# A change to a kernel

A Trainium2 kernel in raw Bass. Each change is traced through the code before it is run; then its result is given, and at the end why.

## The inputs

From the reference program:

~~~python
D_MODEL = 1024
BATCH = 1
SEQ = 512
DEPTH = 2
GRID_W = 64
CTX_LEN = 256
N_EVEN = (DEPTH + 1) // 2
N_ODD = DEPTH // 2
HEAD_DIM = 64
BLK = 128
POOL_WINDOWS = (2, 4, 8, 16)
POOL_GROUPS = 4
POOL_CH = D_MODEL // 2
POOL_GC = POOL_CH // POOL_GROUPS
B_HEADS = (D_MODEL // 2) // HEAD_DIM
B_KV = B_HEADS // 4
WINDOW = 128
AB_IN = POOL_CH + (B_HEADS + 2 * B_KV) * HEAD_DIM
C_HEADS = D_MODEL // HEAD_DIM
C_KV = C_HEADS // 4
C_IN = (C_HEADS + 2 * C_KV) * HEAD_DIM
D_FF = (8 * D_MODEL // 3) // 128 * 128
ROPE_BASE = 10000.0
EPS = 1e-6
NEG = -1e30
kernel_name = "hybrid_pool_window_global_convffn_dit"
_drawn_inputs = setup_inputs
def setup_inputs(seed: int = 0) -> dict:
    key = jax.random.key(seed)
    ks = jax.random.split(key, 24)
    f32 = jnp.float32
    D = D_MODEL
    def nrm(k, shape, s):
        return jax.random.normal(k, shape, f32) * s
    return {
        "x": nrm(ks[0], (BATCH, SEQ, D), 1.0),
        "c": nrm(ks[1], (BATCH, D), 1.0),
        "ctx": nrm(ks[2], (BATCH, CTX_LEN, D), 1.0),
        "c_ctx": nrm(ks[3], (D,), 1.0),
        "ada_w": nrm(ks[4], (DEPTH, D, 6 * D), 0.5 * D ** -0.5),
        "ada_b": nrm(ks[5], (DEPTH, 6 * D), 0.02),
        "mix_pre_g": 1.0 + nrm(ks[6], (DEPTH, D), 0.02),
        "mix_post_g": 1.0 + nrm(ks[7], (DEPTH, D), 0.02),
        "ffn_pre_g": 1.0 + nrm(ks[8], (DEPTH, D), 0.02),
        "ffn_post_g": 1.0 + nrm(ks[9], (DEPTH, D), 0.02),
        "ab_w_in": nrm(ks[10], (N_EVEN, D, AB_IN), D ** -0.5),
        "ab_w_out": nrm(ks[11], (N_EVEN, POOL_CH + B_HEADS * HEAD_DIM, D), D ** -0.5),
        "pool_w": nrm(ks[12], (N_EVEN, POOL_GROUPS, POOL_GC, POOL_GC), POOL_GC ** -0.5),
        "pool_scale": 1.0 + nrm(ks[13], (N_EVEN, POOL_CH), 0.1),
        "sink_logit": nrm(ks[14], (N_EVEN, B_KV, B_HEADS // B_KV), 0.5),
        "c_w_qkv": nrm(ks[15], (N_ODD, D, C_IN), D ** -0.5),
        "c_w_out": nrm(ks[16], (N_ODD, C_HEADS * HEAD_DIM, D), D ** -0.5),
        "c_q_g": 1.0 + nrm(ks[17], (N_ODD, HEAD_DIM), 0.02),
        "c_k_g": 1.0 + nrm(ks[18], (N_ODD, HEAD_DIM), 0.02),
        "ffn_w_up": nrm(ks[19], (DEPTH, D, 2 * D_FF), D ** -0.5),
        "ffn_conv_w": nrm(ks[20], (DEPTH, 3, 2 * D_FF), 3 ** -0.5),
        "ffn_conv_b": nrm(ks[21], (DEPTH, 2 * D_FF), 0.02),
        "ffn_w_down": nrm(ks[22], (DEPTH, D_FF, D), D_FF ** -0.5),
    }
def setup_inputs(seed=0):
    import zlib
    import numpy as np
    out = dict(_drawn_inputs(seed))
    spreads = {}
    factors = {'mix_pre_g': 7.853,
     'mix_post_g': 6.608,
     'ffn_pre_g': 5.258,
     'ffn_post_g': 7.096,
     'sink_logit': 8.0,
     'c_q_g': 8.0,
     'c_k_g': 8.0,
     'ffn_conv_b': 5.403}
    for name, (base, spread) in spreads.items():
        noise = np.random.default_rng([zlib.crc32(name.encode()), seed]).standard_normal(out[name].shape)
        drawn = base * np.exp(spread * noise) if base else spread * noise
        out[name] = __import__('jax').numpy.asarray(drawn.astype(out[name].dtype))
    for name, factor in factors.items():
        out[name] = (out[name] * factor).astype(out[name].dtype)
    return out
~~~

## The kernel

This version passes the check below. Parts that the changes do not touch are left out, as marked.

~~~python
from contextlib import ExitStack
import concourse.bass as bass
from concourse import mybir
F32 = mybir.dt.float32
F32R = mybir.dt.float32r
BF16 = mybir.dt.bfloat16
ALU = mybir.AluOpType
ACT = mybir.ActivationFunctionType
AX_X = mybir.AxisListType.X
P = 128
BANK = 512
D = 1024
KC = D // P
SEQ, CTX = 512, 256
LAT_T, CTX_T = SEQ // P, CTX // P
ALL_T = LAT_T + CTX_T
TOK = SEQ + CTX
# ... lines 18 to 24 left out
C_HEADS, C_KV = 16, 4
DFF = (8 * D // 3) // 128 * 128
FT = DFF // P
# ... lines 28 to 35 left out
FIRST_UNIT = {}
_n = 0
for _k, _v in UNITS.items():
    FIRST_UNIT[_k] = _n
# ... lines 40 to 50 left out
def attention_groups(l):
    ctx = [LAT_T, LAT_T + 1]
    if l == 1:
        return [(j, n, list(range(ALL_T)), {}) for n in range(LAT_T) for j in range(C_KV)]
    out = []
    for n in range(LAT_T):
# ... lines 57 to 64 stand in the diff
    for p in range(ADA0_PAIRS):
        at.setdefault(4 * (p // 3) + p % 3, []).append(("A", p, 0))
    slot = max(at) + 1
    at[slot] = [("P", 0, 0)]
    for n, (half, what) in enumerate((h, w) for w in "ZU" for h in range(2)):
        at[slot + 1 + 2 * n] = [(what, half, 0)]
        at[slot + 2 + 2 * n] = [(what.lower(), half, 0)]
    return at, slot + 9
def fill_steps(l):
    if l == 0:
        at, slot = fill_ada()
# ... lines 76 to 85 left out
    for n in range(OUT_DONE[1]):
        first = 3 * (C_KV * n + 5) + 2
# ... lines 88 to 93 left out
def attention_steps(groups, order, fill):
# ... lines 95 to 102 left out
    for g in range(len(groups) + 1):
        n = len(groups[g - 1][2]) if g else 0
        at = {c * slots // n: c for c in range(n)}
        slot = 0
# ... lines 107 to 132 left out
def hybrid_backbone_kernel(nc, x_in, c, ctx_in, c_ctx, ada_w, ada_b, mix_pre_g, mix_post_g, ffn_pre_g,
# ... lines 134 to 137 left out
    with es:
# ... lines 139 to 157 left out
        w_hi = keep("w_hi", [P, 4, 1024], F32R)
        w_lo = keep("w_lo", [P, 4, 1024], F32R)
# ... lines 160 to 170 left out
        gate_rows = keep("gate_rows", [P, D])
# ... lines 172 to 177 left out
        select = keep("select", [P, 64])
        select_v = keep("select_v", [P, 2, 32])
# ... lines 180 to 203 left out
        beside_up = ada_memory("up", conv_at + 3 * 4 * TOK, [gate_at, gate_at + KB4, split_at + 3 * KB4, split_at + 7 * KB4],
# ... lines 205 to 260 left out
        act_g, a = sb("act_g", [P, FT, TOK], F32, region)
# ... lines 262 to 270 left out
        g_hi, b = sb("g_hi", [P, 3, TOK], F32R, b)
        g_lo, b = sb("g_lo", [P, 3, TOK], F32R, b)
# ... lines 273 to 275 left out
        ps = es.enter_context(nc.psum_tensor("ps", [P, 8, BANK], F32))
        psf = ps[:, :, :].rearrange("p b n -> p (b n)")
        def bank(n, width=BANK):
            return psf[:, n * BANK:n * BANK + width]
        def sem(name):
            return es.enter_context(nc.semaphore(name))
# ... lines 282 to 288 left out
        lo_split = sem("w_lo_split")
# ... lines 290 to 292 left out
        def s(name):
            if name not in sems:
                sems[name] = sem(name)
            return sems[name]
        def norm_base(tag, what):
            tags = ("mix0", "ffn0", "mix1", "ffn1")
            before = tags[:tags.index(tag)]
# ... lines 300 to 311 left out
        def after_phase(eng, n):
            for k in ("pe", "act", "dve", "pool"):
                eng.wait_ge(closed[k], n)
        def unit_slot(phase, u):
            return u % RINGS[phase[:-1]]
        def load_unit(sp, phase, m, src, width, turn=0, per_turn=0):
            n = FIRST_UNIT[phase] + m
            if n >= RAW:
                sp.wait_ge(lo_split, turn * per_turn + (n - RAW + 1))
# ... lines 321 to 341 left out
        def out_split_lo(pool, l, u):
            n = FIRST_UNIT[f"out{l}"] + u
            pool.wait_ge(hi_split, n + 1)
            nc.gpsimd.tensor_tensor(out_w(l, 1, u), four(raw[:, n % RAW, :]), out_w(l, 0, u).bitcast(F32),
                                    ALU.subtract).then_inc(lo_split, 1)
        def out_half0(pe, l, t, k, acc):
            tt = slice(t * P, (t + 1) * P)
# ... lines 349 to 352 left out
        def split_hi(act, phase, m, width, turn=0, per_turn=0, free=True):
            n = FIRST_UNIT[phase] + m
            act.wait_ge(landed[n % RAW], turn * (16 * per_turn // RAW) + 16 * (n // RAW + 1))
            if free:
                ring = RINGS[phase[:-1]]
                act.wait_ge(used[phase], turn * per_turn + (m - ring + 1))
            nc.scalar.activation(w_hi[:, unit_slot(phase, m), 0:width], raw[:, n % RAW, 0:width],
                                 ACT.Copy).then_inc(hi_split, 1)
        def split_lo(pool, phase, m, width, turn=0, per_turn=0, by=nc.gpsimd):
            n = FIRST_UNIT[phase] + m
            pool.wait_ge(hi_split, turn * per_turn + (n + 1))
            slot = unit_slot(phase, m)
            by.tensor_tensor(w_lo[:, slot, 0:width], raw[:, n % RAW, 0:width],
                                    w_hi[:, slot, 0:width].bitcast(F32), ALU.subtract).then_inc(lo_split, 1)
        def wait_split(pe, phase, m, turn=0, per_turn=0):
            pe.wait_ge(lo_split, turn * per_turn + (FIRST_UNIT[phase] + m + 1))
        def mm3(outp, s_hi, s_lo, m_hi, m_lo, first, last):
            nc.tensor.matmul(outp, s_hi, m_hi, start=first, stop=False, skip_group_check=True)
            nc.tensor.matmul(outp, s_hi, m_lo, start=False, stop=False, skip_group_check=True)
            return nc.tensor.matmul(outp, s_lo, m_hi, start=False, stop=last, skip_group_check=True)
# ... lines 373 to 409 left out
        def setup_vector(dve):
            nc.vector.memset(cstat[:, :, :], 0.0).then_inc(s("setup_dve"), 1)
            nc.vector.memset(minus_half[:, :], -0.5).then_inc(s("setup_dve"), 1)
            nc.vector.memset(select[:, :], 0.0).then_inc(s("setup_dve"), 1)
            nc.vector.memset(gate_rows[:, :], 0.0).then_inc(s("setup_dve"), 1)
            dve.wait_ge(s("setup_dve"), 3)
            nc.vector.memset(select[:, 32:33], 1.0).then_inc(s("setup_dve"), 1)
# ... lines 417 to 438 left out
        START_MACS = 8
# ... lines 440 to 442 left out
        def ada_load(sp, n, mem, l, rows, cols_, turn=0):
            sp.wait_ge(s("ada_mac"), turn * (2 * KC) + (START_MACS + 2 * (n - ADA_RING + 1)))
            sp.dma_start(mem[1][n % ADA_RING][:, :], ada_w[l, rows, cols_]).then_inc(s(f"ada_landed{n % ADA_RING}"), 16)
# ... lines 446 to 455 left out
        def ada_mac(dve, mem, n, k, turn=0):
            acc, slots = mem[0], mem[1]
            if k == 0:
                dve.wait_ge(s("ada_sum"), turn + (2 + n // KC))
            else:
                dve.wait_ge(s("ada_mac"), turn * (2 * KC) + (START_MACS + 2 * n))
            dve.wait_ge(s(f"ada_landed{n % ADA_RING}"), turn * (16 * KC // ADA_RING) + 16 * (n // ADA_RING + 3))
            ada_products(acc, slots[n % ADA_RING][:, :], k)
        def ada_products(acc, w, k):
            for v in range(2):
# ... lines 466 to 471 left out
                op.then_inc(s("ada_mac"), 1)
# ... lines 473 to 675 left out
        def proj_first(pe, l, tag):
            phase, (kind, _, width, _, _) = f"proj{l}", PROJ[l][0]
            def chunk(k):
# ... lines 679 to 681 left out
                slot, c0 = unit_slot(phase, k // 2), (k % 2) * width
# ... lines 683 to 692 left out
        def proj_tensor(pe, l):
# ... lines 694 to 697 left out
            def turn(n):
                _, kind, _, heads, _ = tiles[n]
                blocks = heads if kind == "q" else 2 * heads
                pe.wait_ge(s(f"qk_steps{l}"), base[n + 1])
                if kind == "kv" and l == 0:
                    pe.wait_ge(s(f"k_dup{l}"), n + 1)
                for b in range(tb[n + 1] - tb[n]):
                    nb = tb[n] + b
                    if nb >= 2:
                        pe.wait_ge(s(f"turned_read{l}"), nb - 1)
                    for i in range(4):
                        mm = nc.tensor.transpose(bank(2 + nb % 2)[:, i * P:(i + 1) * P],
                                                 qks_at(l, n)[:, (4 * b + i) * P:(4 * b + i + 1) * P].bitcast(F32), ident[:, :])
                    mm.then_inc(s(f"qk_turned{l}"), 1)
            m = n = 0
            for gi, (kind, _, width, nt, _) in enumerate(PROJ[l]):
                def wv(part, k, c0, w):
                    slot = unit_slot(phase, m + k // 2)
# ... lines 716 to 729 left out
                else:
                    for batch in tile_batches(l, gi, nt):
# ... lines 732 to 737 left out
                        for k in range(KC) if gi or batch != [0] else ():
                            if batch[0] == 0 and k % 2 == 0:
                                wait_split(pe, phase, m + k // 2)
                            for i, t in enumerate(batch):
                                tt = slice(t * P, (t + 1) * P)
# ... lines 743 to 785 left out
        def proj_scalar(act, l, before):
# ... lines 787 to 792 left out
            def read_turned(n):
                _, kind, t, heads, h0 = tiles[n]
                for b in range(tb[n + 1] - tb[n]):
# ... lines 796 to 798 left out
                    tt = slice(t * P, (t + 1) * P)
# ... lines 800 to 927 left out
        def proj_vector(dve, l, before):
# ... lines 929 to 942 left out
            for n, (gi, kind, t, heads, h0) in enumerate(tiles):
# ... lines 944 to 980 left out
                nc.vector.tensor_tensor(a[:, :, 0:half], a[:, :, 0:half], b[:, :, half:HD],
                                        ALU.subtract).then_inc(steps, 1)
# ... lines 983 to 1008 left out
                nc.vector.tensor_tensor(lo, a, hi.bitcast(F32), ALU.subtract).then_inc(steps, 1)
# ... lines 1010 to 1022 left out
        def pool_difference(dve, f):
# ... lines 1024 to 1031 left out
            nc.vector.scalar_tensor_tensor(out=ubuf[:, f, lo:UBUF - PAD], in0=acc[:, lo:UBUF - PAD],
                                           scalar=1.0 / POOL_WINDOWS[f], in1=ubuf[:, f, lo:UBUF - PAD],
                                           op0=ALU.mult, op1=ALU.subtract).then_inc(s("pool_d32"), 1)
        def pool_split(dve, f):
# ... lines 1036 to 1038 left out
            nc.vector.tensor_tensor(d_lo[f % 2], ubuf[:, f, :], d_hi[f % 2].bitcast(F32),
                                    ALU.subtract).then_inc(s("pool_d"), 1)
        def pool_lo(dve, f):
            dve.wait_ge(s("pool_hi"), 2 * f + 2)
            for c0, w in STREAMS:
                nc.vector.scalar_tensor_tensor(out=hT_lo[:, f, c0:c0 + w], in0=bank(4 + 2 * (f % 2), 1024)[:, c0:c0 + w],
                                               scalar=cols[:, 48 + f:49 + f], in1=hT_hi[:, f, c0:c0 + w].bitcast(F32),
                                               op0=ALU.mult, op1=ALU.subtract).then_inc(s("pool_out"), 2)
        def attn_setup(l):
            groups = attention_groups(l)
            first = [0]
# ... lines 1050 to 1083 left out
        def ada0_fold(pe, half):
# ... lines 1085 to 1088 left out
            nc.tensor.matmul(ps[ADA0_ROW:ADA0_ROW + 32, FILL_BANK, :], fold[:, half, :], ada0_part[:, :], start=True, stop=True,
                             skip_group_check=True).then_inc(s("ada0_folded"), 1)
# ... lines 1091 to 1117 left out
        def attn_tensor(pe, l, before):
            groups, steps, first = attn_setup(l)
# ... lines 1120 to 1125 left out
            for kind, g, i in steps:
# ... lines 1127 to 1148 left out
                if kind == "S":
# ... lines 1150 to 1155 left out
                    for part in range(2):
                        for p0, k0, w in pieces:
                            mm = nc.tensor.matmul(sc[:, p0:p0 + w], lhs, k_t[:, part, j, k0:k0 + w],
                                                  start=part == 0 and p0 % BANK == 0, stop=part == 1,
                                                  skip_group_check=True)
# ... lines 1161 to 1174 left out
                elif kind == "V":
# ... lines 1176 to 1181 left out
                    nc.tensor.matmul(bank(O_BANK), vt, pT_hi[:, cg % PT, :], start=i == 0, stop=False,
                                     skip_group_check=True)
# ... lines 1184 to 1187 left out
        def attn_scalar(act, l, before):
            groups, steps, first = attn_setup(l)
            after_phase(act, before)
            for kind, g, i in steps:
# ... lines 1192 to 1221 left out
                elif kind == "O":
                    if g == len(groups) - 1:
                        act.wait_ge(s(f"prob_turned{l}"), first[-1])
                        for m in (4, 5):
                            split_hi(act, f"out{l}", m, 1024, free=False)
                    act.wait_ge(s(f"pv{l}"), first[g + 1])
# ... lines 1228 to 1240 left out
        def attn_vector(dve, l, before):
            groups, steps, first = attn_setup(l)
# ... lines 1243 to 1254 left out
            for kind, g, i in steps:
# ... lines 1256 to 1276 left out
                elif kind == "T":
                    cg = first[g] + i
                    dve.wait_ge(s(f"pT_hi{l}"), cg + 1)
                    nc.vector.tensor_tensor(pT_lo[:, cg % PT, :], bank(4 + cg % 2), pT_hi[:, cg % PT, :].bitcast(F32),
                                            ALU.subtract).then_inc(s(f"pT_lo{l}"), 1)
                elif kind == "O":
                    if g == len(groups) - 1:
                        split_lo(dve, f"out{l}", 4, 1024, by=nc.vector)
                    dve.wait_ge(s(f"pv{l}"), first[g + 1])
# ... lines 1286 to 1297 left out
        def split_output(eng, l, groups, g):
# ... lines 1299 to 1306 left out
            tt = slice(n * P, (n + 1) * P)
            eng.tensor_copy(hT_hi[:, cc, tt], o_tmp[:, g % 2, :, :]).then_inc(s(f"o_split{l}"), 1)
            eng.wait_ge(s(f"o_split{l}"), 2 * g + 1)
            eng.tensor_tensor(hT_lo[:, cc, tt], o_tmp[:, g % 2, :, :], hT_hi[:, cc, tt].bitcast(F32),
                              ALU.subtract).then_inc(s(f"o_split{l}"), 1)
        def attn_pool(pool, l, before):
            groups, steps, first = attn_setup(l)
# ... lines 1314 to 1330 left out
        def gate_tensor(pe, l, tag, sub, halves):
            for i in halves:
# ... lines 1333 to 1336 left out
                nc.tensor.matmul(bank(6 + i % 2), ident[:, row:row + 1].broadcast_to([P, P]),
                                 gate_rows[:, half * BANK:(half + 1) * BANK],
                                 start=True, stop=True, skip_group_check=True).then_inc(s(f"{tag}_gate_mm"), 1)
# ... lines 1340 to 1359 left out
        def post_root(pool, tag, nt, t):
            pool.wait_ge(s(f"{tag}_ysq"), square_at(tag, nt, 1, t) + 1)
            nc.gpsimd.tensor_tensor(ssum[:, 0, t:t + 1], ssum[:, 0, t:t + 1], ssum[:, 1, t:t + 1],
                                    ALU.add).then_inc(s(f"{tag}_yr"), 1)
            pool.wait_ge(s(f"{tag}_yr"), 3 * t + 1)
            nc.gpsimd.tensor_scalar(ssum[:, 0, t:t + 1], ssum[:, 0, t:t + 1], 1.0 / D, EPS, ALU.mult,
                                    ALU.add).then_inc(s(f"{tag}_yr"), 1)
            pool.wait_ge(s(f"{tag}_yr"), 3 * t + 2)
            nc.gpsimd.tensor_tensor(rms[:, t:t + 1], ssum[:, 0, t:t + 1], minus_half[:, 0:1],
                                    ALU.pow).then_inc(s(f"{tag}_yr"), 1)
        def post_pool(pool, tag, nt, then):
            for t in range(nt):
                post_root(pool, tag, nt, t)
# ... lines 1373 to 1376 left out
        def first_halves(nt, t, tag):
            if tag == "mixpost1":
# ... lines 1379 to 1384 stand in the diff
            nc.vector.tensor_tensor(y0_(t), y0_(t), four(gate[:, int(t >= LAT_T), 0:BANK]),
                                    ALU.mult).then_inc(s(f"{tag}_post"), 1)
# ... lines 1387 to 1390 left out
        def post_gate(dve, tag, nt, t, acc, y1):
# ... lines 1392 to 1394 left out
            nc.vector.tensor_tensor(y1, acc, gate[:, int(t >= LAT_T), BANK:D], ALU.mult).then_inc(s(f"{tag}_post"), 1)
# ... lines 1396 to 1416 left out
            return [item for batch in out_batches(l, nt) for item in batch]
        def out_sequence(l, nt):
# ... lines 1419 to 1425 stand in the diff
            for m in range(8):
                half, u = divmod(m, 4)
                if l == 0 and m == 3:
                    after_phase(sp, 4)
# ... lines 1430 to 1438 left out
        def mid_turn(pe, l, j):
            tiles, _, k0, nk = norm_steps(l)[j]
            tag, w = f"ffn{l}", len(tiles) * P
            pe.wait_ge(s("norm_xn"), norm_base(tag, "xn") + tiles[-1] + 1)
            if j >= 3:
                pe.wait_ge(s("norm_split"), norm_base(tag, "split") + 2 * (j - 2))
            for i in range(nk):
                k = k0 + i
                for n, t in enumerate(tiles):
                    mm = nc.tensor.transpose(bank(TURN_BANKS[j % 3])[:, i * w + n * P:i * w + (n + 1) * P],
                                             xn[:, t, k * P:(k + 1) * P], ident[:, :])
            mm.then_inc(s("norm_turned"), 1)
        def mid_wait_split(pe, l, j):
            pe.wait_ge(s("norm_split"), norm_base(f"ffn{l}", "split") + 2 * (j + 1))
        def out_tensor(pe, l, nt):
# ... lines 1454 to 1463 left out
            for n, batch in enumerate(batches):
                last = n == len(batches) - 1
# ... lines 1466 to 1468 left out
                for k in range(KC):
                    for half, t in batch:
# ... lines 1471 to 1475 left out
                        else:
# ... lines 1477 to 1479 left out
                            slot, c0 = unit_slot(phase, m), (k % 2) * BANK
                            tt = slice(t * P, (t + 1) * P)
                            mm = mm3(acc, hT_hi[:, k, tt], hT_lo[:, k, tt], w_hi[:, slot, c0:c0 + BANK],
                                     w_lo[:, slot, c0:c0 + BANK], k == 0, k == KC - 1)
                        if k == KC - 1:
                            mm.then_inc(s(f"{tag}_acc"), 1)
                    if last and k in (1, 3, 5):
# ... lines 1487 to 1496 stand in the diff
            phase = f"up{l}"
            steps = norm_steps(l)
            first = len([g for g in steps if g[0] == MID_TILES[l][0]])
            def product(u, j, i):
                tiles, _, k0, _ = steps[j]
                k, c0, w = k0 + i, tiles[0] * P, len(tiles) * P
                kk = slice(k * P, (k + 1) * P)
                return mm3(bank(2 * u, 1024)[:, c0:c0 + w], w_hi[:, u, kk], w_lo[:, u, kk],
                           hT_hi[:, k, c0:c0 + w], hT_lo[:, k, c0:c0 + w], k == 0 and c0 % BANK == 0, k == KC - 1)
            for j in range(first):
                mid_wait_split(pe, l, j)
                for i in range(steps[j][3]):
                    for u in range(3):
# ... lines 1510 to 1519 stand in the diff
                    if u == 0:
                        mid_wait_split(pe, l, j)
                    for i in range(steps[j][3]):
                        mm = product(u, j, i)
                    if u == 0 and j == first:
                        mid_turn(pe, l, first + 3)
# ... lines 1526 to 1536 left out
        def mid_split(dve, l, j):
            tiles, _, k0, nk = norm_steps(l)[j]
            tag, c0, w = f"ffn{l}", tiles[0] * P, len(tiles) * P
            kk = slice(k0, k0 + nk) if nk > 1 else k0
            h = turned_step(l, j)
            dve.wait_ge(s("norm_h32"), norm_base(tag, "h32") + j + 1)
            nc.vector.tensor_copy(hT_hi[:, kk, c0:c0 + w], h).then_inc(s("norm_split"), 1)
            dve.wait_ge(s("norm_split"), norm_base(tag, "split") + 2 * j + 1)
            nc.vector.tensor_tensor(hT_lo[:, kk, c0:c0 + w], h, hT_hi[:, kk, c0:c0 + w].bitcast(F32),
                                    ALU.subtract).then_inc(s("norm_split"), 1)
        def out_scalar(act, l, nt):
# ... lines 1548 to 1559 left out
            def up_split(m):
                act.wait_ge(s(f"out{l}_w_used"), m + 1)
                split_hi(act, f"up{l}", m, 1024, free=False)
# ... lines 1563 to 1587 left out
            else:
# ... lines 1589 to 1591 left out
                x_square(act, "ffn1", tag, nt, 0)
                x_square(act, "ffn1", tag, nt, 1)
# ... lines 1594 to 1603 stand in the diff
                x_square(act, "ffn1", tag, nt, 2)
                x_square(act, "ffn1", tag, nt, 3)
                for j in range(4, len(norm_steps(l))):
                    mid_shift(act, l, j)
        def out_pool(pool, l, nt):
            tag, then = f"mixpost{l}", f"ffn{l}"
            early, late = MID_TILES[l]
            for t in early:
                post_root(pool, tag, nt, t)
                if t:
                    x_rms(pool, then, t - 1)
            x_rms(pool, then, early[-1])
# ... lines 1616 to 1624 stand in the diff
        def out_vector(dve, l, nt):
            tag, then = f"mixpost{l}", f"ffn{l}"
            split_lo(dve, f"out{l}", 7, 1024, by=nc.vector)
# ... lines 1628 to 1631 left out
            def gated(t):
                post_gate(dve, tag, nt, t, out_acc(l, nt, 1, t), y1(t))
            def added(t):
                post_add(dve, tag, nt, t, y0(t), y1(t))
            if l == 0:
# ... lines 1637 to 1651 left out
                mid_split(dve, l, 5)
                x_normed(dve, then, 4)
                mid_split(dve, l, 6)
                x_normed(dve, then, 5)
                for j in range(7, len(norm_steps(l))):
                    mid_split(dve, l, j)
            else:
# ... lines 1659 to 1675 stand in the diff
                for j in range(4, len(norm_steps(l))):
# ... lines 1677 to 1696 stand in the diff
            if l == 0:
                for half in range(2):
                    nc.tensor.matmul(ps[96:128, 6 + half, :], select[:, 0:32],
                                     rope[:, :, :, :].rearrange("p a t n -> p (a t n)")[:, 0:BANK],
# ... lines 1701 to 1706 stand in the diff
                    acc = bank(2 * (m % 3), 1024)
                    for k in range(KC):
                        kk = slice(k * P, (k + 1) * P)
                        for c0, w in streams:
# ... lines 1711 to 1731 stand in the diff
            T = nt * P
            act.sem_inc(s(f"gated{l}"), 1)
            act.sem_inc(s(f"gelu{l}"), 1)
            def turn(i, last):
                for m in range(TURN):
                    b = m % 2
                    col = i * 3 + (m // 2 + b * FT)
                    act.wait_ge(used[phase], i * TURN + (m + 1))
                    act.wait_ge(s(f"gated{l}") if b else s(f"gelu{l}"), i * 3 + (m // 2 + 1))
                    nc.scalar.activation((conv_a, conv_b)[b][:, 0:T], bank(2 * (m % 3), 1024)[:, 0:T], ACT.Identity,
                                         bias=convb[:, l, bass.ds(col, 1)],
                                         scale=convw[l][:, 1, bass.ds(col, 1)]).then_inc(s(f"center{l}"), 1)
                    if not (last and m >= TURN - 3):
# ... lines 1745 to 1750 stand in the diff
                        nc.scalar.activation(gelu[:, 0:T], conv_a[:, 0:T], ACT.Gelu_apprx_tanh).then_inc(s(f"gelu{l}"), 1)
# ... lines 1752 to 1758 stand in the diff
            with pool.Fori(0, TURNS - 1) as i:
                for m in range(3, 3 + TURN):
                    split_lo(pool, f"up{l}", m, 1024, i, TURN)
            for m in range(3, TURN):
                split_lo(pool, f"up{l}", m + TURN * (TURNS - 1), 1024)
            for m in range(3):
                split_lo(pool, f"down{l}", m, BANK)
            close(pool, "pool")
        def up_vector(dve, l, nt):
            streams = STREAMS[:1 if nt == LAT_T else 2]
# ... lines 1769 to 1783 stand in the diff
                    for c0, w in streams:
                        nc.vector.scalar_tensor_tensor(out=cv[:, c0 + 1:c0 + w], in0=acc[:, c0:c0 + w - 1],
                                                       scalar=convw[l][:, 0, bass.ds(col, 1)], in1=cv[:, c0 + 1:c0 + w],
                                                       op0=ALU.mult, op1=ALU.add).then_inc(s(f"tap0_{l}"), 1)
                    for v, (c0, w) in enumerate(streams):
                        dve.wait_ge(s(f"tap0_{l}"), i * (TURN * ns) + (m * ns + v + 1))
                        op = nc.vector.scalar_tensor_tensor(out=cv[:, c0:c0 + w - 1], in0=acc[:, c0 + 1:c0 + w],
                                                            scalar=convw[l][:, 2, bass.ds(col, 1)], in1=cv[:, c0:c0 + w - 1],
                                                            op0=ALU.mult, op1=ALU.add)
                        if v == ns - 1:
                            op.then_inc(s(f"taps{l}"), 1)
                    if b:
                        dve.wait_ge(s(f"taps{l}"), i * TURN + (m + 4))
# ... lines 1797 to 1811 stand in the diff
            for half in range(2):
                if l == 0 and half:
                    after_phase(sp, 6)
                    ada_small_loads(sp, beside_up, 1, range(6))
                with sp.Fori(0, DTURNS) as i:
# ... lines 1817 to 1833 stand in the diff
                wait_split(pe, phase, half * FT + m, i, 3)
                pe.wait_ge(s(f"g_lo{l}"), i * 3 + (half * FT + m + 1))
            for half in range(2):
# ... lines 1837 to 1848 left out
                if half == 0:
                    ready(DTURNS - 1, 0, half)
                    unit(DTURNS - 1, 0, half, False, False, range(nt)).then_inc(used[phase], 1)
                for t in range(nt):
                    for m in range(1 - half, 3):
                        if t == 0:
                            ready(DTURNS - 1, m, half)
                        mm = unit(DTURNS - 1, m, half, False, m == 2, (t,))
# ... lines 1857 to 1859 left out
                pe.drain().then_inc(used[phase], 3 if half else 1)
            close(pe, "pe")
# ... lines 1862 to 1874 stand in the diff
                with act.Fori(1, DTURNS) as i:
                    for m in range(3):
                        down_split(act, l, nt, half, m, i)
                if half == 0:
                    down_split(act, l, nt, 1, 0, 0)
                for t in range(nt):
                    act.wait_ge(s(f"{tag}_acc"), half * nt + t + 1)
                    if half == 0:
                        first_half_scalar(act, tag, bank(t), y0d[:, t, :])
                    else:
                        square_scalar(act, tag, 1, t, nt, four(bank(t)), sqjd)
                        if l == 0:
                            x_squares(act, "mix1", tag, nt, t)
                if half == 0:
                    for m in range(1, 3):
                        down_split(act, l, nt, 1, m, 0)
                    if nt == ALL_T:
                        gate_scalar(act, tag, (2, 3))
                    for t in range(nt):
                        act.wait_ge(s(f"{tag}_y0"), t + 1)
                        square_scalar(act, tag, 0, t, nt, four(y0d[:, t, :]), sqjd)
# ... lines 1896 to 1920 stand in the diff
            split_activations(1, 0, DTURNS // 2)
            if l == 0:
                ada_columns(dve, 2, 1, range(6), 6)
                ada_gates(dve, beside_up, 2, 96, 12)
            first_half_vector(dve, f"ffnpost{l}", nt, lambda t: four(y0d[:, t, :]))
            split_activations(1, DTURNS // 2, DTURNS)
            post_vector(dve, f"ffnpost{l}", nt, bank, lambda t: four(y0d[:, t, :]), (t0d, t1d), None if l else "mix1")
            close(dve, "dve")
        block = es.enter_context(nc.Block())
        NT = {0: ALL_T, 1: LAT_T}
# ... lines 1931 to 1953 left out
        def _(pe):
# ... lines 1955 to 1957 left out
            for l in range(2):
                b = 5 * l
                norm_tensor(pe, f"mix{l}", b + 2, proj_first(pe, l, f"mix{l}"))
                proj_tensor(pe, l)
                attn_tensor(pe, l, b + 4)
# ... lines 1963 to 1969 stand in the diff
            start_scalar(act)
            for l in range(2):
                b = 5 * l
                norm_scalar(act, f"mix{l}", b + 2, proj_prefetch(l)[0])
                proj_scalar(act, l, b + 3)
# ... lines 1975 to 1981 stand in the diff
            start_pool(pool)
            for l in range(2):
                b = 5 * l
                norm_pool(pool, b + 2, proj_prefetch(l)[1])
                proj_pool(pool, l, b + 3)
# ... lines 1987 to 1993 stand in the diff
            after_phase(dve, 1)
            start_vector(dve)
            for l in range(2):
                b = 5 * l
                norm_vector(dve, f"mix{l}", b + 2)
                proj_vector(dve, l, b + 3)
# ... lines 2000 to 2006 stand in the diff
    grid_w, n_freq = 64, HD // 4
    pos = np.arange(SEQ)
# ... lines 2009 to 2011 left out
    rope = np.zeros((2, TOK, HD), np.float32)
# ... lines 2013 to 2041 left out
~~~

## The check

Each version is built for the chip and then run in the instruction-level simulator with its race detector on. The run must end, and the outputs must be finite and agree with the reference within bounds. A version can fail by a data race, a semaphore race, a deadlock, NaN or inf, wrong values, a read of memory that it has not written, or a refusal by the build. The simulator fills memory that was never written with NaN and refuses most reads of bytes that still belong to an earlier tile.

## Change 1, to the kernel above

~~~diff
--- before.py
+++ after.py
@@ -57,8 +57,8 @@
         near = [m for m in (n - 1, n, n + 1) if 0 <= m < LAT_T]
         out += [(j, n, ctx + near, {m: int(m > n) for m in near if m != n}) for j in range(B_KV)]
     return out + [(j, n, ctx, {}) for n in ctx for j in range(B_KV)]
-INTERLEAVE = ("S0 S1 F E0 D0 C S2 E1 C F D1 C C E2 S3 F D2 C E3 D3 F C".split(),
-              "S0 S1 F E0 D0 C C S2 F E1 D1 C C E2 S3 F D2 C C E3 D3".split())
+INTERLEAVE = ("S0 S1 F E0 D0 C S2 E1 C F D1 C E2 S3 D2 C C E3 D3 F C F".split(),
+              "S0 S1 F F E0 D0 C C E1 S2 C D1 C E2 S3 D2 C C E3 D3 F".split())
 OUT_DONE = (4, 3)
 def fill_ada():
     at = {}
@@ -1379,6 +1379,9 @@
                 return OUT_DONE[1] + (t >= 2)
             return nt
         def post_count(nt, t, step, tag=""):
+            if tag == "mixpost1":
+                place = t % 2 + 1 if step == 1 else 2 * (t % 2) + step + 1
+                return first_halves(nt, t, tag) + 6 * (t // 2) + place
             return first_halves(nt, t, tag) + 3 * t + step
         def first_half_gate(dve, tag, nt, t, y0_):
             dve.wait_ge(s(f"{tag}_ysq"), square_at(tag, nt, 0, t) + 1)
@@ -1419,7 +1422,7 @@
             return [(0, t) for t in range(OUT_DONE[l])] + out_order(l, nt)
         OUT_BANKS = ((1, 3, 0, 2, 4, 5, 1, 3), (0, 2, 4, 1, 3))
         TURN_BANKS = (6, 7, 5)
-        TURN_BEHIND = ({5: 0, 6: 1, 7: 2}, {3: 0, 4: 1, 5: 2})
+        TURN_BEHIND = ({6: (0,), 7: (1, 2)}, {3: (0,), 4: (1,), 5: (2,)})
         MID_TILES = (((0, 1, 2, 3), (4, 5)), ((0, 1), (2, 3)))
         def out_sync(sp, l):
             w = (ab_w_out, c_w_out)[l][0]
@@ -1487,10 +1490,10 @@
                         mm.then_inc(s(f"out{l}_w_used"), 1)
                     if l == 1 and n == 0 and k == 1:
                         gates()
-                    if last and k in TURN_BEHIND[l]:
-                        if TURN_BEHIND[l][k] == 0:
+                    for j in TURN_BEHIND[l].get(k, ()) if last else ():
+                        if j == 0:
                             pe.wait_ge(s(f"{tag}_gate"), 4 if nt == ALL_T else 2)
-                        mid_turn(pe, l, TURN_BEHIND[l][k])
+                        mid_turn(pe, l, j)
                 if l == 0 and n == 1:
                     gates()
         def up_first_tensor(pe, l):
@@ -1510,10 +1513,12 @@
                         if j == 0 and i == 0:
                             wait_split(pe, phase, u)
                         product(u, j, i)
+                    if l == 1 and j == first - 1 and i == 0:
+                        mid_turn(pe, l, first)
                 if l == 0 or j + 3 < first:
                     mid_turn(pe, l, j + 3)
             if l == 1:
-                for j in range(first, first + 3):
+                for j in range(first + 1, first + 3):
                     mid_turn(pe, l, j)
             for u in range(3):
                 for j in range(first, len(steps)):
@@ -1594,10 +1599,10 @@
                 first_half(3)
                 up_split(0)
                 mid_shift(act, l, 0)
+                up_split(1)
                 mid_shift(act, l, 1)
-                up_split(1)
+                up_split(2)
                 mid_shift(act, l, 2)
-                up_split(2)
                 second_half(2)
                 second_half(3)
                 mid_shift(act, l, 3)
@@ -1616,9 +1621,8 @@
             split_lo(pool, f"up{l}", 0, 1024)
             split_lo(pool, f"up{l}", 1, 1024)
             if l == 0:
-                post_root(pool, tag, nt, late[0])
-            split_lo(pool, f"up{l}", 2, 1024)
-            for t in late[1 - l:]:
+                split_lo(pool, f"up{l}", 2, 1024)
+            for t in late:
                 post_root(pool, tag, nt, t)
             for t in late:
                 x_rms(pool, then, t)
@@ -1659,17 +1663,22 @@
                 dve.wait_ge(s(f"{tag}_gate"), 2)
                 for t in range(OUT_DONE[1]):
                     first_half_gate(dve, tag, nt, t, y0)
-                for t in (0, 1):
-                    gated(t)
-                    added(t)
+                gated(0)
+                gated(1)
+                added(0)
+                added(1)
                 x_normed(dve, then, 0)
                 x_normed(dve, then, 1)
                 first_half_gate(dve, tag, nt, 3, y0)
-                for j in range(3):
-                    mid_split(dve, l, j)
-                for t in (2, 3):
-                    gated(t)
-                    added(t)
+                mid_split(dve, l, 0)
+                mid_split(dve, l, 1)
+                dve.wait_ge(lo_split, FIRST_UNIT[f"up{l}"] + 2)
+                split_lo(dve, f"up{l}", 2, 1024, by=nc.vector)
+                mid_split(dve, l, 2)
+                gated(2)
+                gated(3)
+                added(2)
+                added(3)
                 mid_split(dve, l, 3)
                 x_normed(dve, then, 2)
                 x_normed(dve, then, 3)
@@ -1677,20 +1686,26 @@
                     mid_split(dve, l, j)
         TURN = 6
         TURNS = 2 * FT // TURN
+        MAC_AT = 2
         def up_sync(sp, l):
-            def turn(i, with_ada):
+            def turn(i, ada_ends, ada_begins):
                 for m in range(TURN):
                     c0 = (m // 2) * P + (m % 2) * DFF
                     src = ffn_w_up[l][:, bass.ds(i * (3 * P) + c0, P)].rearrange("(k p) n -> p k n", p=P)
                     load_unit(sp, f"up{l}", m, src, 1024, i, TURN)
-                    if with_ada and m >= 2:
-                        if m == 2:
+                    if ada_begins and m >= MAC_AT + 2:
+                        if m == MAC_AT + 2:
                             sp.wait_ge(s("mixpost0_post"), post_count(ALL_T, ALL_T - 1, 1))
-                        for k in (2 * m - 4, 2 * m - 3):
-                            ada_load(sp, k, beside_up, 1, slice(k * P, (k + 1) * P), bass.ds(i * D, D), i)
-            with sp.Fori(0, TURNS - 1) as i:
-                turn(i, l == 0)
-            turn(TURNS - 1, False)
+                        ada_pair(i, m - (MAC_AT + 2))
+                    if ada_ends and m < MAC_AT:
+                        ada_pair(i - 1, m + KC // 2 - MAC_AT)
+            def ada_pair(i, n):
+                for k in (2 * n, 2 * n + 1):
+                    ada_load(sp, k, beside_up, 1, slice(k * P, (k + 1) * P), bass.ds(i * D, D), i)
+            turn(0, False, l == 0)
+            with sp.Fori(1, TURNS - 1) as i:
+                turn(i, l == 0, l == 0)
+            turn(TURNS - 1, l == 0, False)
         def up_tensor(pe, l, nt):
             phase = f"up{l}"
             streams = STREAMS[:1 if nt == LAT_T else 2]
@@ -1701,6 +1716,8 @@
                                      start=True, stop=True, skip_group_check=True)
             def turn(i, with_ada, first=0, ada_streams=1):
                 for m in range(first, TURN):
+                    if with_ada and m == MAC_AT:
+                        ada_sums(i, ada_streams)
                     wait_split(pe, phase, m, i, TURN)
                     pe.wait_ge(s(f"taps{l}"), i * TURN + (m + 1))
                     slot = unit_slot(phase, m)
@@ -1711,21 +1728,22 @@
                             mm = mm3(acc[:, c0:c0 + w], w_hi[:, slot, kk], w_lo[:, slot, kk],
                                      hT_hi[:, k, c0:c0 + w], hT_lo[:, k, c0:c0 + w], k == 0, k == KC - 1)
                     mm.then_inc(used[phase], 1)
-                if with_ada:
-                    pe.wait_ge(s("ada_mac"), i * (2 * KC) + (START_MACS + 2 * KC))
-                    pe.wait_ge(s("ada_selector"), i * 2 + 2)
-                    for v in range(ada_streams):
-                        for half in range(2):
-                            mm = nc.tensor.matmul(ps[96:128, 6 + half, :], select_v[:, v, :],
-                                                  beside_up[0][:, v, half * BANK:(half + 1) * BANK],
-                                                  start=False, stop=True, skip_group_check=True)
-                    mm.then_inc(s("ada_sum"), 1)
-            turn(0, l == 0, first=3, ada_streams=2)
+            def ada_sums(i, ada_streams):
+                pe.wait_ge(s("ada_mac"), i * (2 * KC) + START_MACS)
+                pe.wait_ge(s("ada_selector"), i * 2)
+                for v in range(ada_streams):
+                    for half in range(2):
+                        mm = nc.tensor.matmul(ps[96:128, 6 + half, :], select_v[:, v, :],
+                                              beside_up[0][:, v, half * BANK:(half + 1) * BANK],
+                                              start=False, stop=True, skip_group_check=True)
+                mm.then_inc(s("ada_sum"), 1)
+            turn(0, False, first=3)
             if l == 0:
                 turn(1, True, ada_streams=2)
-            with pe.Fori(2 if l == 0 else 1, TURNS - 1) as i:
+                turn(2, True, ada_streams=2)
+            with pe.Fori(3 if l == 0 else 1, TURNS - 1) as i:
                 turn(i, l == 0)
-            turn(TURNS - 1, False)
+            turn(TURNS - 1, l == 0)
             close(pe, "pe")
         def up_scalar(act, l, nt):
             phase = f"up{l}"
@@ -1745,6 +1763,8 @@
                         split_hi(act, phase, m + 3, 1024, i, TURN)
                     else:
                         split_hi(act, f"down{l}", m - (TURN - 3), BANK, free=False)
+                    if last and m == 3:
+                        down_activation(act, l, nt, 0, 0, first=True)
                     if not b:
                         act.wait_ge(s(f"taps{l}"), i * TURN + (m + 4))
                         act.wait_ge(s(f"gated{l}"), i * 3 + (m // 2 + 1))
@@ -1752,7 +1772,7 @@
             with act.Fori(0, TURNS - 1) as i:
                 turn(i, False)
             turn(TURNS - 1, True)
-            for m in range(3):
+            for m in (1, 2):
                 down_activation(act, l, nt, m, 0)
             close(act, "act")
         def up_pool(pool, l):
@@ -1769,15 +1789,13 @@
             T = nt * P
             ns = len(streams)
             dve.sem_inc(s(f"taps{l}"), 3)
-            def turn(i, with_ada):
-                if with_ada:
-                    dve.wait_ge(s("ada_sum"), i + 2)
-                    for v in range(2):
-                        nc.vector.tensor_copy(select_v[:, v, :], select[:, bass.ds(i * 2 + (22 - v), 32)]
-                                              ).then_inc(s("ada_selector"), 1)
+            def turn(i, with_ada, last=False):
                 for m in range(TURN):
                     b = m % 2
                     col = i * 3 + (m // 2 + b * FT)
+                    if l == 0 and last and m == MAC_AT:
+                        dve.wait_ge(s("ada_sum"), 8)
+                        nc.vector.tensor_copy(gate_rows[96:128, :], psf[96:128, 6 * BANK:8 * BANK])
                     dve.wait_ge(s(f"center{l}"), i * TURN + (m + 1))
                     cv = (conv_a, conv_b)[b]
                     acc = bank(2 * (m % 3), 1024)
@@ -1797,15 +1815,19 @@
                         dve.wait_ge(s(f"gelu{l}"), i * 3 + (m // 2 + 2))
                         nc.vector.tensor_tensor(act_g[:, bass.ds(i * 3 + m // 2, 1), 0:T].rearrange("p a n -> p (a n)"),
                                                 gelu[:, 0:T], conv_b[:, 0:T], ALU.mult).then_inc(s(f"gated{l}"), 1)
-                    if l == 0 and not with_ada and m == 1:
-                        dve.wait_ge(s("ada_sum"), 8)
-                        nc.vector.tensor_copy(gate_rows[96:128, :], psf[96:128, 6 * BANK:8 * BANK])
-                    if with_ada and m < 4:
-                        for k in (2 * m, 2 * m + 1):
+                    if last and m == 4:
+                        down_remainder(dve, l, nt, 0, 0, 0, first=True)
+                    if with_ada and m == MAC_AT:
+                        dve.wait_ge(s("ada_sum"), i + 2)
+                        for v in range(2):
+                            nc.vector.tensor_copy(select_v[:, v, :], select[:, bass.ds(i * 2 + (22 - v), 32)]
+                                                  ).then_inc(s("ada_selector"), 1)
+                    if with_ada and m >= MAC_AT:
+                        for k in (2 * (m - MAC_AT), 2 * (m - MAC_AT) + 1):
                             ada_mac(dve, beside_up, k, k, i)
             with dve.Fori(0, TURNS - 1) as i:
                 turn(i, l == 0)
-            turn(TURNS - 1, False)
+            turn(TURNS - 1, False, last=True)
             close(dve, "dve")
         DTURNS = FT // 3
         def down_sync(sp, l):
@@ -1817,17 +1839,19 @@
                     for m in range(3):
                         src = ffn_w_down[l][bass.ds(i * (3 * P) + m * P, P), half * BANK:(half + 1) * BANK]
                         load_unit(sp, f"down{l}", half * FT + m, src, BANK, i, 3)
-        def down_tensor(pe, l, before, nt):
+        def down_tensor(pe, l, nt):
             phase, tag = f"down{l}", f"ffnpost{l}"
-            after_phase(pe, before)
             gate_tensor(pe, l, tag, 1, (0, 1))
             def unit(i, m, half, first, last, tiles):
                 slot = unit_slot(phase, m)
                 for t in tiles:
                     if half and first:
                         pe.wait_ge(s(f"{tag}_y0"), t + 1)
+                    if first and not half:
+                        pe.wait_ge(s(f"taps{l}"), TURNS * TURN + t // 2 + 1)
                     tt = slice(t * P, (t + 1) * P)
-                    mm = mm3(bank(t), g_hi[:, slot, tt], g_lo[:, slot, tt], w_hi[:, slot, 0:BANK],
+                    gh, gl = first_g() if first and not half else (g_hi[:, slot, :], g_lo[:, slot, :])
+                    mm = mm3(bank(t), gh[:, tt], gl[:, tt], w_hi[:, slot, 0:BANK],
                              w_lo[:, slot, 0:BANK], first, last)
                 return mm
             def ready(i, m, half):
@@ -1862,13 +1886,15 @@
         def down_split(act, l, nt, half, m, i=0):
             split_hi(act, f"down{l}", half * FT + m, BANK, i, 3)
             down_activation(act, l, nt, m, i)
-        def down_activation(act, l, nt, m, i):
+        def first_g():
+            return w_hi[:, 3, 0:TOK], w_lo[:, 3, 0:TOK]
+        def down_activation(act, l, nt, m, i, first=False):
             T = nt * P
-            nc.scalar.activation(g_hi[:, m, 0:T], act_g[:, bass.ds(i * 3 + m, 1), 0:T].rearrange("p a n -> p (a n)"),
+            g = first_g()[0] if first else g_hi[:, m, :]
+            nc.scalar.activation(g[:, 0:T], act_g[:, bass.ds(i * 3 + m, 1), 0:T].rearrange("p a n -> p (a n)"),
                                  ACT.Copy).then_inc(s(f"g_hi{l}"), 1)
-        def down_scalar(act, l, before, nt):
+        def down_scalar(act, l, nt):
             tag = f"ffnpost{l}"
-            after_phase(act, before)
             for half in range(2):
                 if half == 0:
                     gate_scalar(act, tag, (0, 1))
@@ -1896,25 +1922,27 @@
             if l == 0:
                 x_squares(act, "mix1", tag, nt, nt)
             close(act, "act")
-        def down_pool(pool, l, before, nt):
-            after_phase(pool, before)
+        def down_pool(pool, l, nt):
             for half in range(2):
                 with pool.Fori(1 - half, DTURNS) as i:
                     for m in range(3):
                         split_lo(pool, f"down{l}", half * FT + m, BANK, i, 3)
             post_pool(pool, f"ffnpost{l}", nt, None if l else "mix1")
             close(pool, "pool")
-        def down_vector(dve, l, before, nt):
+        def down_remainder(dve, l, nt, half, m, i, first=False):
             T = nt * P
-            after_phase(dve, before)
+            dve.wait_ge(s(f"g_hi{l}"), i * 3 + (half * FT + m + 1))
+            gh, gl = first_g() if first else (g_hi[:, m, :], g_lo[:, m, :])
+            nc.vector.tensor_tensor(gl[:, 0:T], act_g[:, bass.ds(i * 3 + m, 1), 0:T].rearrange("p a n -> p (a n)"),
+                                    gh[:, 0:T].bitcast(F32), ALU.subtract).then_inc(s(f"g_lo{l}"), 1)
+        def down_vector(dve, l, nt):
             def split_activations(half, first, last):
                 with dve.Fori(first, last) as i:
                     for m in range(3):
-                        dve.wait_ge(s(f"g_hi{l}"), i * 3 + (half * FT + m + 1))
-                        nc.vector.tensor_tensor(g_lo[:, m, 0:T],
-                                                act_g[:, bass.ds(i * 3 + m, 1), 0:T].rearrange("p a n -> p (a n)"),
-                                                g_hi[:, m, 0:T].bitcast(F32), ALU.subtract).then_inc(s(f"g_lo{l}"), 1)
-            split_activations(0, 0, DTURNS)
+                        down_remainder(dve, l, nt, half, m, i)
+            for m in (1, 2):
+                down_remainder(dve, l, nt, 0, m, 0)
+            split_activations(0, 1, DTURNS)
             if l == 0:
                 dve.wait_ge(s("ffnpost0_gate_mm"), 4)
                 ada_bias(dve, beside_up, 2, 10, 96, 12, gate_rows[96:108, :])
@@ -1963,7 +1991,7 @@
                 out_tensor(pe, l, NT[l])
                 up_first_tensor(pe, l)
                 up_tensor(pe, l, NT[l])
-                down_tensor(pe, l, b + 6, NT[l])
+                down_tensor(pe, l, NT[l])
         @block.scalar
         def _(act):
             setup_scalar(act)
@@ -1975,7 +2003,7 @@
                 attn_scalar(act, l, b + 4)
                 out_scalar(act, l, NT[l])
                 up_scalar(act, l, NT[l])
-                down_scalar(act, l, b + 6, NT[l])
+                down_scalar(act, l, NT[l])
         @block.gpsimd
         def _(pool):
             close(pool, "pool")
@@ -1987,7 +2015,7 @@
                 attn_pool(pool, l, b + 4)
                 out_pool(pool, l, NT[l])
                 up_pool(pool, l)
-                down_pool(pool, l, b + 6, NT[l])
+                down_pool(pool, l, NT[l])
         @block.vector
         def _(dve):
             setup_vector(dve)
@@ -2000,7 +2028,7 @@
                 attn_vector(dve, l, b + 4)
                 out_vector(dve, l, NT[l])
                 up_vector(dve, l, NT[l])
-                down_vector(dve, l, b + 6, NT[l])
+                down_vector(dve, l, NT[l])
 def shape_constants():
     import numpy as np
     ident = np.eye(P, dtype=np.float32)
~~~

### Trace

1. Hunks in order.
- `INTERLEAVE`: F and C tokens move, and in row 1 E1 now stands before S2.
- `post_count`: new numbering for `mixpost1`.
- `TURN_BEHIND`: tuples; l=0 turns move to k=6 and 7.
- `up_first_tensor`: `mid_turn(first)` earlier for l=1.
- `out_scalar`, `out_pool`, `out_vector`: up unit 2 of l=1 split by the Vector engine; gated/added paired.
- `up_*`: ada loads, MACs and sums shifted by `MAC_AT = 2`.
- First down activation goes to `w_hi[:, 3]`/`w_lo[:, 3]`.
- `down_*`: `after_phase(b + 6)` removed on four engines; `taps` waits added.

2. INTERLEAVE. Row 0 had 4 F and 6 C; the new row has F at places after S1, C, D3 and C, so 4, and C 1+1+1+2+1 = 6. Row 1: F 3 and 3, C 6 and 2+1+1+2 = 6. D0 still precedes S2 and D1 still precedes S3. The generator's middle is left out; the slot totals are kept.

3. post_count. For t=0,1 the base is `first_halves` = 3. Issue: gated(0) 4, gated(1) 5, added(0) 6,7, added(1) 8,9. Formula: step 1 gives 3+1, 3+2; step 2 gives 3+3, 3+5; step 3 gives 3+4, 3+6. For t=2,3: base 4+6 = 10, then 11, 12, 13/14, 15/16, matching. A step-0 caller would get place 1 for even t and 3 for odd t; no printed line has one. Is `y1(t)` distinct for t and t+1? Its definition is left out; pairing needs two buffers. Open, small risk.

4. Turns. For l=0, 0 at k=6, then 1 and 2 at k=7; order kept, so `norm_turned` counts hold. For l=1 `first` is 4 (DVE does mid_split 0..3 before the late x_normed calls). `mid_turn(4)` sits after the u loop at j=3, i=0, once. It waits for `norm_xn` of tile 3 and `norm_split` base+4; bank `TURN_BANKS[1]` = 7 was last read by step 1, whose split is the fourth increment. The remaining range is 5, 6, then 7 as before. x_normed(3) needs mid_shift(3), whose turn was issued after j=0. No cycle.

5. Up unit 2 on DVE, l=1. Can increments to `lo_split` mix? DVE waits for `FIRST_UNIT + 2`, so Pool's units 0 and 1 have landed. Pool's unit 3 needs `hi_split` for it, which needs `used` ≥ 1, and PE's unit 0 completes only after product u=2 passed `wait_split` 2. Ordered. Cycle? DVE needs up_split(2), which sits after mid_shift(1) and needs `out_w_used` ≥ 3 from PE's k=5; PE's turns up to there need `norm_xn` of tiles 0 and 1, issued earlier by DVE. It runs.

6. Ada numbers. TURNS = 42/6 = 7. SP: turn 0 loads k 0..3 at m=4,5; turns 1..5 load k 4..7 of i-1 at m=0,1 and k 0..3 of i; turn 6 finishes i=5. Six chunks of 8, same order. DVE in turn i does pairs at m=2..5. PE `ada_sums(i)` waits for mac 16i+8: i=1 gives 24 = 8+16, the macs of turn 0; selector 2 = two copies. Sums at turns 1..6 raise `ada_sum` from 2 to 8; DVE turn i waits for i+2: turn 0 2, turn 1 3, turn 5 7, and the last turn 8. Two streams are used at turns 1 and 2, the former 0 and 1.

7. Deadlock there? DVE turn i, m=4 needs k=4, loaded after up unit (i+1, 0). That load waits for an earlier split in turn i; even a two-slot raw ring asks for m=4's split, which ACT issues at its m=1. k=4 waits for mac k=0 at DVE m=2 (ring of four, from the four addresses). k=6 waits for mac 2 at m=3 and is consumed at m=5. PE's sum in turn i needs only DVE's turn i-1. No cycle.

8. Slot 3 aliasing. `beside_up` lists `split_at + 3 * KB4` and `split_at + 7 * KB4`; by the shapes these appear to be `w_hi[:, 3]` and `w_lo[:, 3]`. Does the first activation overwrite live ada weights? The last mac reading them is DVE turn 5, m=5. ACT's write is turn 6, m=3, after `used` for that unit; PE passed `ada_sums(6)`, waiting for all 104 macs, before it. DVE's `w_lo` write waits for `g_hi`, which ACT raises after that `used`. For l=1 the last readers are out matmuls, long complete. 768 columns fit in 1024, and up/down rings of three leave slot 3 alone. The later `ada_small_loads` follow half-0 loads whose `lo_split` waits imply unit 0 was used.

9. Removed phase wait on PE. Down writes bank(t) for t 0..5. Last up units: m=3 in banks 0,1, m=4 in 2,3, m=5 in 4,5. `taps` after m is 36+m+4: 43, 44, 45; the waits are 42+t//2+1 = 43, 44, 45. ACT's centre read precedes each tap. Exact.

10. Gate matmuls in banks 6 and 7 versus the DVE copy `gate_rows[96:128, :]`. PE's m=5 waited for `taps` ≥ 42, the m=2 tap of the last turn; the copy stands before it on DVE. The Trainium skill says VectorE's queue is strict FIFO, and its VectorE page warns of read-after-write on one engine, not this case. The v=0 tap, which has no increment, also leans on a later increment. Closed. ACT writes `gate`, which holds ada slots 0 and 1, after all macs.

11. g buffers. `g_hi`: ACT 0 (in slot 3), 1, 2 gives 1..3; `g_lo` likewise on DVE. PE's `ready(0,0,0)` needs 1. DVE's writes to `g_lo` 1,2 follow its m=5 tap, so PE's up reads, ACT's gelu and conv reads are over. At i=1, m=0, `g_hi[0]` waits for down `used` ≥ 1. Half 1's first unit takes `g_hi[:, slot]`, as its writer does. Pool's later splits wait for `hi_split`, which carries `used`.

12. Each removed wait has a replacement in counts that match. The riskiest access is the first down activation in slot 3 over ada weights, closed by `ada_mac` ≥ 104 on PE before `used`. What remains is hidden `y1` storage and the step generator; the forecast is a pass.

Verdict before the run: it passes the check (chance of passing: 77 in 100).

### Result

The version passed the check. It also gave the right result on a Trainium2 chip.

## Why change 1 passed

A near version failed with a semaphore race:

~~~text
SemaphoreRace: DVE (I-13122) increments semaphore 109:w_lo_split from 126 to 127 and is not ordered after SP (I-613)'s wait for it >= 125, which can be met by Pool (I-10619) (incremented it to 125) and also by this update: on hardware the wait may pass after either.
~~~

From that version to this one:

~~~diff
--- before.py
+++ after.py
@@ -1673,4 +1673,5 @@
                 mid_split(dve, l, 0)
                 mid_split(dve, l, 1)
+                dve.wait_ge(lo_split, FIRST_UNIT[f"up{l}"] + 2)
                 split_lo(dve, f"up{l}", 2, 1024, by=nc.vector)
                 mid_split(dve, l, 2)
~~~

`lo_split` counts units by position: `load_unit` lets SP refill a `raw` slot at `n - RAW + 1`, taking the count to mean every unit up to there is split. DVE already adds to this counter for out units 4 and 7. The change also takes unit 2 of up1 from Pool and gives it to DVE, right behind Pool's units 0 and 1.

The message has DVE raising it from 126 to 127. If that is unit 2, which ends at `FIRST_UNIT + 3`, then `FIRST_UNIT["up1"]` is 124 and SP's wait for 125 stands for unit 0, whose increment is Pool's I-10619. Without the added line, DVE in `split_lo` waits only for `hi_split`, which ACT raises and which says nothing about Pool's splits of units 0 and 1. DVE's increment could arrive first and supply the 125; SP could then refill the `raw` slot of unit 0 while Pool still reads it. That overwrite was not run.

`dve.wait_ge(lo_split, FIRST_UNIT[f"up{l}"] + 2)` holds DVE at 126, so both Pool increments have landed and 125 is already met. Afterwards Pool's unit 3 needs ACT's split, which needs `used` ≥ 1, and PE waits for unit 2 through `wait_split` before its u=2 product. The deciding rule lies behind the message: a wait must not be open to an increment that it did not count and that is ordered neither after the wait nor after the increments that it counted.

The trace in hindsight. The forecast was right. Step 5 decided it: it asked whether two engines' increments to `lo_split` can mix, closed the early side with DVE's wait at `FIRST_UNIT + 2`, and closed the later side through `used`. It did not name SP's slot refill, the wait in the near message.

Step 12 called a different access the riskiest, while the near failure lay in step 5.

Step 4 took `first` as 4 with `norm_steps` left out, step 7 assumed a four-slot ada ring, step 8 inferred the slot addresses and rings of three, and steps 2 and 3 left the generator and the `y1` storage open. The two passes raise no fault there, for the check's inputs and the chip run made.

To carry over. When one unit of a counted stream moves to another engine, check that its increment is ordered after the earlier increments of that semaphore or after the waits that count them, and that the next engine's increment is ordered after it or after the waits that count it, because another queue may read the count as a position.
